# A change to a kernel

A Trainium2 kernel in raw Bass. Each change is traced through the code before it is run; then its result is given, and at the end why.

## The inputs

From the reference program:

~~~python
D_MODEL = 1024
BATCH = 1
SEQ = 256
DEPTH = 2
D_MIX = D_MODEL
D_A = D_MIX // 4
H_A = 4
HD_A = D_A // H_A
CHUNK = 128
D_B = D_MIX // 2
H_B = 4
DH_B = D_B // (2 * H_B)
D_C = D_MIX // 4
G_C = 4
GD_C = D_C // G_C
POOL_WINDOWS = (2, 4, 8, 16)
D_IN = 2 * D_A + 3 * D_B + D_C
Q_BLOCK = 128
NUM_BUCKETS = 32
MAX_EXACT = NUM_BUCKETS // 2
MAX_DISTANCE = 128
D_FF = 2816
N_EXPERTS = 8
TOP_K = 2
D_FF_EXPERT = 3584
N_DENSE = (DEPTH + 1) // 2
N_MOE = DEPTH // 2
ALPHA = (2 * DEPTH) ** 0.25
BETA = (8 * DEPTH) ** -0.25
EPS = 1e-5
F32 = jnp.float32
BRANCH_W = D_MODEL // 2
N_BRANCH = 3
NSA_HEADS = 8
NSA_GROUPS = 2
NSA_HPG = NSA_HEADS // NSA_GROUPS
NSA_DH = BRANCH_W // NSA_HEADS
NSA_KV = NSA_GROUPS * NSA_DH
CMP_BLOCK = 32
CMP_STRIDE = 16
CMP_HIDDEN = 2 * NSA_DH
SEL_BLOCK = 64
SEL_TOPK = 8
WINDOW = 512
RET_HEADS = 4
RET_DV = BRANCH_W // RET_HEADS
RET_DK = RET_DV // 2
RET_CHUNK = 128
ROPE_BASE = 10000.0
CONV_CH = BRANCH_W
CONV_WIDTH = 31
REL_BUCKETS = 32
def setup_inputs(seed=0):
    out = dict(first_inputs(seed))
    for name, value in second_inputs(seed + 1).items():
        if name != "x":
            out[name + "_2"] = value
    return out
def setup_inputs(seed=0):
    import zlib
    import numpy as np
    out = dict(_drawn_inputs(seed))
    spreads = {}
    factors = {'gmlp_bs': 6.241,
     'diff_subln_g': 4.886,
     'cmp_pe_k_2': 3.604,
     'ret_gn_2': 2.932,
     'conv_b_2': 2.988,
     'conv_ln_b_2': 6.472}
    for name, (base, spread) in spreads.items():
        noise = np.random.default_rng([zlib.crc32(name.encode()), seed]).standard_normal(out[name].shape)
        drawn = base * np.exp(spread * noise) if base else spread * noise
        out[name] = jnp.asarray(drawn.astype(out[name].dtype))
    for name, factor in factors.items():
        out[name] = (out[name] * factor).astype(out[name].dtype)
    return out
~~~

## The kernel

This version passes the check below. Parts that the changes do not touch are left out, as marked.

~~~python
import math
import numpy as np
import concourse.bass as bass
from concourse import mybir
from contextlib import ExitStack
F32 = mybir.dt.float32
F32R = mybir.dt.float32r
I32 = mybir.dt.int32
U32 = mybir.dt.uint32
ALU = mybir.AluOpType
ACT = mybir.ActivationFunctionType
AX = mybir.AxisListType
P = 128
SEQ, D = 256, 1024
TB = SEQ // P
# ... lines 16 to 18 left out
D_FF, N_EXP, D_FFE = 2816, 8, 3584
# ... lines 20 to 35 left out
EXPERT_LEAD, UNIT_LEAD = EXPERT_HIGHS - 1, EXPERT_HIGHS
REACH = SEQ + P
ALIGN = 512
CAP, FEW, THIN = P, P // 2, P // 4
MANY, LARGE = N_EXP // 2, 2
# ... lines 41 to 43 left out
assert SEQ <= (1 + FLAGS) * FEW and SEQ <= CAP + 2 * FEW and 2 * SEQ // (MANY + 1) <= 2 * FEW
# ... lines 45 to 94 left out
        used = [0] * len(spans)
        for n in range(count):
            open_ = [(self.last[i], i, free) for i, of in enumerate(spans) for a, b, free in of if a <= n < b]
            last, i, free = min(open_)
            used[i] += 1
            self.slot.append(i)
            self.free.append(max(last + 1, free))
            self.loads.append(used[i])
            self.last[i] = n
def layers2(first, end, free):
    return [(l * LAYER2 + first, l * LAYER2 + end, l * LAYER2 + free) for l in range(DEPTH)]
RAW1 = Ring(len(STREAM1), UNITS * [[(0, len(STREAM1), 0)]] + 3 * [[(LENT1, MIX1_AT, 0)]])
HIGH1 = Ring(len(STREAM1), (HIGHS + 2) * [[(0, len(STREAM1), 0)]] + 4 * [[(FF1_AT, MIX1_AT, 0)]])
RAW2 = Ring(len(STREAM2), UNITS * [[(0, len(STREAM2), 0)]] + [layers2(PROBS_DONE + 5, LAYER2, PROBS_DONE)])
HIGH2 = Ring(len(STREAM2), HIGHS * [[(0, len(STREAM2), 0)]] + [[(0, 10, 0)] + layers2(44, LAYER2 + 10, 0)]
             + [layers2(56, 78, 53)]
             + 2 * [[(0, 8, 0)] + layers2(MERGED, LAYER2 + 8, 0)])
PAIRS1 = sorted(range((UNITS + 1) // 2), key=lambda i: max(RAW1.last[2 * i:2 * i + 2]))
HIGH_PAIRS1 = sorted(range(HIGHS // 2), key=lambda i: max(HIGH1.last[2 * i:2 * i + 2]))
class Tally:
    def __init__(self):
        self.n = 0
    def take(self, k=1):
        self.n += k
        return self.n - k
class Signals:
    def __init__(self, sem, suffix=""):
        self.unit_loaded = [sem(f"unit_loaded{i}{suffix}") for i in range(UNITS + (1 if suffix else 3))]
        self.high_ready = sem("high_ready" + suffix)
        self.low_ready = sem("low_ready" + suffix)
        self.unit_done = sem("unit_done" + suffix)
        self.tile_full = sem("tile_full" + suffix)
        self.tile_evac = sem("tile_evac" + suffix)
        self.sum_full = sem("sum_full" + suffix)
        self.sum_evac = sem("sum_evac" + suffix)
        self.turned_high = sem("turned_high" + suffix)
        self.aux_full = sem("aux_full" + suffix)
        self.aux_evac = [sem(f"aux_evac{i}{suffix}") for i in range(4)]
        self.vec = sem("vec" + suffix)
        self.gated = sem("gated" + suffix)
        self.picked = sem("picked" + suffix)
class Counts:
    def __init__(self):
        self.unit, self.split, self.tile, self.full = Tally(), Tally(), Tally(), Tally()
        self.aux, self.gated, self.picked, self.own = (Tally() for _ in range(4))
        self.turned, self.silu, self.back = Tally(), Tally(), Tally()
        self.added = Tally()
        self.sums, self.summed, self.spare = Tally(), Tally(), Tally()
PARAMS1, PARAMS2, CMP2, TABLES2, FILLS = 1 + 9 * DEPTH, 4, 4, 4, 5
RING_FULL, CMP_LOAD_AT = UNITS - 1, 12
NORM_STAGE = [1, 2, 4, None, 5, 8, 9, 12, 13]
GAIN_ROW, GAIN_AFTER = [0, 0, 0, 0, 2, 0, 1, 2, 0], [None, 0, 1, 2, None, 4, 4, 4, 5]
EXPERT_CHUNKS, EXPERT_ROWS = EXPERT_COLS // 512, EXPERT_COLS // D
TILE_UNITS, BACK_UNITS = KC // EXPERT_CHUNKS, D_FFE // P // EXPERT_ROWS
MOE_UNITS = 2 * MOE_TILES * TILE_UNITS + BACK_UNITS
PAIRS, PAIR_UNITS = MOE_TILES // 2, 2 * TILE_UNITS
PAIRED, FIRST_UNITS = 2 * PAIRS * PAIR_UNITS, 2 * MOE_TILES * TILE_UNITS
assert FIRST_UNITS == 2 * BACK_UNITS
LAST_TILE = MOE_TILES - 1
TAIL_AT, SCATTER_AT, GATES_AT = 1, (3, 5), 7
CHOOSE_AT, GATHER_AT = 13, (18, 18, 20, 20, 22, 22, 24, 24)
GROUP = 4
# ... lines 157 to 163 stand in the diff
GAIN_OPEN = STEP_FIRST[LARGE + 2] + SCATTER_AT[1] + SCATTER_AT[1] // 2 + 2
GAIN_LENT = [(0, STEP_FIRST[LARGE], 1),
             (GAIN_OPEN + EXPERT_OWN, N_EXP * MOE_UNITS - MOE_UNITS // 2, GAIN_OPEN)]
# ... lines 167 to 182 stand in the diff
def gather_order(r):
    return (0, 2, 4, 6) if all(map(unsplit, gathered_lots(r))) else (0, 2, 4, 6, 1, 3, 5, 7)
def bank_lots(r, i):
    return [lot for lot in gathered_lots(r) if i == 0 or not unsplit(lot)]
def gathered_lots(r):
    return [lot for q in gathered_by(r) for lot in lots(q)]
def stationary(lot):
    at, cols = lot[0:2]
    first = at - cols if at < 2 * FEW else at
    return slice(first, first + P)
def gather_columns(lots_):
    first, end = min(lot[0] for lot in lots_), max(lot[0] + lot[1] for lot in lots_)
    if end <= P:
        return slice(0, P)
    return slice(first, max(end, first + P))
def outputs_before(r):
    return sum(1 if few(q) else 3 if q == LARGE else 2 for q in range(r))
def column_of(r):
    return r if r >= N_EXP else MANY + r // 2 if r % 2 else r // 2
def step_units(s):
    if s > N_EXP:
        return [(s - 1, m) for m in range(MOE_UNITS)]
    units = []
    for i in range(FIRST_UNITS):
        if s < N_EXP:
            units.append((s, i))
        if s > 0:
            units += [(r, FIRST_UNITS + k) for r, k in backs_after(s, i)]
    return units
def split_units():
    return [n for n, (r, _) in enumerate(EXPERT_STREAM) if not few(r)]
def large_units():
    at = [n for n, (r, _) in enumerate(EXPERT_STREAM) if r == LARGE]
    assert [EXPERT_STREAM[n][1] for n in at] == list(range(MOE_UNITS))
    return at
def backs_of(s):
    return [] if s < LARGE else [0, 1] if s == LARGE else [s - 1]
def backs_after(s, i):
    if i == FIRST_UNITS - 1:
        units = [BACK_UNITS - 2, BACK_UNITS - 1]
    else:
        units = [i // 2 - 2, i // 2 - 1] if i >= GROUP and i % GROUP == 0 else []
    return [(r, k) for r in backs_of(s) for k in units]
def scattered_at(r, i, late):
    if late is None or r == LARGE:
        return []
    own = [(late, scatter_at(r).index(i))] if i in scatter_at(r) else []
    return own + ([(0, FIRST_SCATTER_AT.index(i))] if r == LARGE + 1 and i in FIRST_SCATTER_AT else [])
def thins_around(r, i):
    if r == LARGE - 1:
        return ([0, 1, 2], []) if i == FIRST_UNITS - 2 else ([], [])
    if r == LARGE + 1:
        return ([FIRST_UNITS + i // 2 - 1, FIRST_UNITS + i // 2], []) if i % GROUP == 2 else ([], [])
    if r != LARGE or i % GROUP and i != 1:
        return [], []
    if i < GROUP:
        return ([3, 4], []) if i == 1 else ([], [])
    return [i + 1, i + 2], [n for n in (i + 3, i + 4) if n < FIRST_UNITS]
def tail_at(s):
    return FEW_TAIL_AT if few(s) else TAIL_AT
def gates_at(s):
    return FEW_GATES_AT if few(s) else GATES_AT
def scatter_at(r):
    return (2, 3) if r == LARGE else FEW_SCATTER_AT if few(r) else SCATTER_AT
def first_place(r, i):
    if r == LARGE:
        m, k = divmod(i % (2 * TILE_UNITS), TILE_UNITS)
        return [i // (2 * TILE_UNITS)], m, k, [m]
    if i < PAIRED:
        pair, at = divmod(i, 2 * PAIR_UNITS)
        m, k = divmod(at, PAIR_UNITS)
        banks = [m] if few(r) else [2 * m, 2 * m + 1]
        return [2 * pair, 2 * pair + 1], m, k, banks
    m, k = divmod(i - PAIRED, TILE_UNITS)
    return [LAST_TILE], m, k, [m if few(r) else 2 * m]
def closes(r, i):
    return first_place(r, i)[2] == (PAIR_UNITS if r != LARGE and i < PAIRED else TILE_UNITS) - 1
def gathers_within(r):
    return gathers(r) and r < N_EXP - 1
def turned_after(r, i):
    if r == LARGE:
        return [i // 4 - 1] if i >= 5 and i % 4 == 1 else []
    if few(r):
        return [i // 4 - 2] if i >= 8 and i % 8 == 0 else []
    return [i // 4 - 2, i // 4 - 1] if i >= 9 and i % 8 == 1 else []
# ... lines 268 to 278 stand in the diff
        if s == N_EXP - 1:
            eng.wait_ge(routed, 2)
            active = [eng.value_load(extra[0:1, j:j + 1], min_val=0, max_val=1) for j in range(EXTRA)]
            if ids:
                named += [eng.value_load(extra[0:1, EXTRA + j:EXTRA + j + 1], min_val=0, max_val=N_EXP - 1)
                          for j in range(EXTRA)]
        body(s, named)
    def further(j):
        if j < EXTRA:
            with eng.If(active[j]):
                body(N_EXP + 1 + j, named)
                further(j + 1)
    further(0)
EXPERT_STREAM = [unit for s in range(N_EXP + 1) for unit in step_units(s)]
def wait(eng, sem, value):
    if not isinstance(value, int) or value > 0:
        eng.wait_ge(sem, value)
def build(nc, A, out):
    ctx = ExitStack()
    with ctx:
        def sb(name, shape, dt=F32, where=ctx):
            return where.enter_context(nc.sbuf_tensor(name, shape, dt))
        def shared(name, shape, where=ctx):
            with ExitStack() as first:
                plain = sb(name, shape, F32, first)
            return plain, sb(name + "_parts", shape, F32R, where)
        def sem(name):
            return ctx.enter_context(nc.semaphore(name))
        units_, units_low = shared("units", [P, (UNITS + 1) * 1024])
        high_ = sb("high", [P, HIGHS * 1024], F32R)
        def part(v, i, cols=1024):
            return v[:, i * cols:(i + 1) * cols]
        ring, lows, highs = ([part(v, i) for i in range(n)]
                             for v, n in ((units_, UNITS + 1), (units_low, UNITS + 1), (high_, HIGHS)))
        x, x_low = shared("x_sb", [P, TB, D])
        nat, nat_parts = shared("nat", [P, TB, D])
        acts = sb("acts", [P, 2, KC, SEQ], F32R)
        act_t = [acts[:, i, :, :] for i in range(2)]
        acc = sb("acc", [P, TB, D])
        zbuf, zparts = shared("zbuf", [P, 8192])
        z = zbuf[:, :].rearrange("p (t b n) -> p t b n", t=8, b=TB)
        def hidden_parts(chunks):
            return [zparts[:, i * chunks * SEQ:(i + 1) * chunks * SEQ].rearrange("p (c t) -> p c t", t=SEQ)
                    for i in range(2)]
        hid1_t, hid2_t = hidden_parts(12), hidden_parts(16)
        gbuf, gparts = shared("gbuf", [P, 5120])
        hs = gbuf[:, 0:2048].rearrange("p (i b n) -> p i b n", i=2, b=TB)
        hu = gbuf[:, 2048:4096].rearrange("p (i b n) -> p i b n", i=2, b=TB)
        br_high = gparts[:, 0:3072].rearrange("p (r c t) -> p r c t", r=3, c=4)
        br_low = [zparts[:, t * 1024:(t + 1) * 1024].rearrange("p (c t) -> p c t", t=SEQ)
                  for t in (7, 4, 5)]
        br_t = [[br_high[:, r, :, :], br_low[r]] for r in range(3)]
        cmp_w1 = gbuf[:, 0:4096].rearrange("p (k l f) -> p k l f", k=2, l=CMP_BLOCK // 2)
        q_buf, q_parts = shared("q_buf", [P, 8 * SEQ])
        k_buf, k_parts = shared("k_buf", [P, 8 * SEQ])
        q_t, k_t = (v[0:64, :].rearrange("p (h t) -> p h t", h=8) for v in (q_buf, k_buf))
        sc, sc_parts = shared("sc", [P, 2, 2, SEQ])
        p_t = part(units_, UNITS).rearrange("p (i n) -> p i n", i=2)
        gain, gain_parts = shared("gain", [P, 3, D])
        bias2, bias2_parts = shared("bias2", [P, NSA_H, SEQ])
        consts = sb("consts_sb", [P, 768 + NSA_H])
        ident, triu, before, iota = (consts[:, i * P:(i + 1) * P] for i in range(4))
# ... lines 341 to 356 left out
        with one:
# ... lines 358 to 383 left out
            rank, gates = (by_round[:, i * TB:(i + 1) * TB, :] for i in range(2))
# ... lines 385 to 394 left out
        gathered_few = [params[:, i * 512:i * 512 + KC * FEW].rearrange("p (c n) -> p c n", n=FEW) for i in range(3)]
# ... lines 396 to 416 left out
        def selection(r):
            return sel_first if r == 0 else sel_t if few(r) else sel_whole
# ... lines 419 to 423 left out
        def hidden_few(r):
            first = 4096 if r == 0 else 0
            return zbuf[:, first:first + D_FFE].rearrange("p (c n) -> p c n", n=CAP)[:, :, 0:FEW]
# ... lines 427 to 440 left out
        def silu_of(r, t):
            if few(r):
                return hs_e[:, (t // 2 + (r != LARGE + 1)) % 2, 0:512 if t < LAST_TILE else 256]
            return hs_e[:, (t + (r == LARGE)) % 2, :]
        def turned_few(r, t, bank):
            chunks = 4 if t < LAST_TILE else 2
            dst = hidden_few(r)[:, 4 * t:4 * t + 2 * chunks, :].rearrange("p (h j) s -> p h j s", h=2)
            return dst, bank[:, 0:chunks * P].rearrange("p (j h n) -> p h j n", h=2, n=FEW)
# ... lines 449 to 528 left out
        S = Signals(sem)
# ... lines 530 to 593 left out
        def expert_unit(sig_, n):
            return n - len(STREAM1) if sig_ is S else -1
# ... lines 596 to 602 left out
        def led_to(sig_, n):
            m = expert_unit(sig_, n)
            own = [of for of in split_at if of > m][:EXPERT_LEAD]
            return n + max([1] + [of - m for of in own if of - m <= UNIT_LEAD])
        def slot(sig_, n):
# ... lines 608 to 611 left out
            where, raw, low = (RAW1, ring1, lows1) if sig_ is S else (RAW2, ring, lows)
            k = where.slot[n]
            return raw[k], low[k], sig_.unit_loaded[k], where.loads[n]
        def done_for_load(sig_, n):
# ... lines 616 to 623 left out
            return (RAW1 if sig_ is S else RAW2).free[n]
        def high_slot(sig_, n):
# ... lines 626 to 628 left out
            return highs1[HIGH1.slot[n]] if sig_ is S else highs2[HIGH2.slot[n]]
        def done_for_high(sig_, n):
# ... lines 631 to 635 left out
            return (HIGH1 if sig_ is S else HIGH2).free[n]
# ... lines 637 to 644 left out
        def _(sp):
            C = Counts()
            def unit(sig_, dst, src, n=None):
                if n is None:
                    n = C.unit.take()
                wait(sp, sig_.unit_done, done_for_load(sig_, n))
                if sig_ is S and n == LENT1:
# ... lines 652 to 676 left out
            def expert_part(r, e, m, n=None):
                w1, w3, w2 = matrices(e)
                if m < PAIRED and r != LARGE:
# ... lines 680 to 694 left out
            def expert(s, named):
                for r, m in step_units(s)[EXPERT_FIRST if s == 0 else 0:]:
                    expert_part(r, 0 if r == 0 else named[r - 1], m)
                if s == 0:
                    sp.wait_ge(order_ready, 1)
                    at = 2 * EXTRA
                    named.extend(sp.value_load(extra[0:1, at + k:at + k + 1], min_val=0, max_val=N_EXP - 1)
                                 for k in [column_of(q) - 1 for q in range(1, N_EXP)])
# ... lines 703 to 808 left out
        def _(pe):
# ... lines 810 to 872 left out
            def wide(units, lhs, between={}, first=0, tail=0, entry=None, early={}):
                banks, weights, both = sum_banks(), [], (0, 1)
                order = [(k, b, both) for b in range(TB) for k in range(first)]
                order += [(k, b, both) for k in range(first, units - tail) for b in range(TB)]
                order += [(k, b, (h,)) for b in range(TB) for h in both for k in range(units - tail, units)]
                turned = {}
                if entry:
                    src, stage = entry
                    turned[0] = turned_at[src is x, stage, 0]
                for k, b, hs_ in order:
                    if entry and (k, b) == (first - 1, 0):
                        turned[1] = turned_at[src is x, stage, 1] = C.aux.n
# ... lines 885 to 906 left out
            def turn(sources, bank=None):
                if bank is None:
# ... lines 909 to 913 left out
            def turn_half(src, b, h, stage=None, bank=None):
                if stage is not None:
# ... lines 916 to 920 left out
            def early_halves(src, stage, left0, left1):
                def first_half():
                    turned_at[src is x, stage, 0] = C.aux.n
                    turn_half(src, 0, 0, stage)
                return {left0: first_half, left1: lambda: turn_half(src, 0, 1, stage)}
            def turn_first(src, stage):
                turned_at[src is x, stage, 0] = C.aux.n
# ... lines 928 to 939 left out
            def enter(src, stage, turned=False):
                weights, chunks = [], 2
                if not turned:
                    turned_at[src is x, stage, 0] = C.aux.n
# ... lines 944 to 946 left out
                for b in range(TB):
                    bank = tile_bank()
                    for k in range(KC // chunks):
# ... lines 950 to 952 left out
                        if k % 2 == 0:
                            evacuated(turned_at[src is x, stage, b] + k // 2)
# ... lines 955 to 962 left out
                        elif k == KC // chunks - 2:
                            turned_at[src is x, stage, 1] = C.aux.n
                            turn_half(src, 1, 0, stage)
            def hidden_layer(src, stage, parts, matrices, turn_hidden, hid_t, last_tail, early):
                enter(src, stage, True)
                entered = True
                for part in parts:
# ... lines 970 to 979 left out
                    wide(sum(width for _, width in part) // P, block_of(hid_t), {
                        0: in_by(turned - TB), 2: lambda: turn_hidden(t, width), 4 * (t - 1): in_by(turned),
                        4 * t: aux_done}, tail=last_tail if part is parts[-1] else 0,
                        early=early if part is parts[-1] else {})
# ... lines 984 to 996 left out
            for l in range(DEPTH):
# ... lines 998 to 1098 left out
                for u in range(UNITS1):
                    if u + 2 < UNITS1:
                        scores(u + 2)
                    turned(u)
                    if u > 0:
                        values(u - 1)
                    between(u)
                values(UNITS1 - 1)
                if l == 0:
                    assert C.aux.n == MIXED1
                turn_first(nat, 3 * l)
                wide(KC, lhs_act, first=BLOCK0_UNITS, tail=TAIL_OUT1, entry=(nat, 3 * l),
                     early=early_halves(x, 1 + 3 * l, 2, 0))
                if l == 0:
                    def turn_hidden(t, width):
                        pe.wait_ge(S.gated, C.gated.take() + 1)
                        turned_at["hidden", C.gated.n] = C.aux.n
                        for b in range(TB):
                            turn([hs[:, t % 2, b, i * P:(i + 1) * P] for i in range(width // P)])
                    hidden_layer(x, 1, FF_PARTS, 2, turn_hidden, hid1_t, TAIL_FF1, early_halves(x, 2, 4, 2))
                else:
                    assert scored_at[1, UNITS1 - 1] + 1 == SCORED1
                    def route(bank, b, half_):
                        evacuated(turned_at[True, 4, b] + half_)
                        for c in range(4 * half_, 4 * half_ + 4):
                            for i, part in enumerate(lhs_act(c, b)):
                                mm = nc.tensor.matmul(bank[:, 0:P], part, router_row[:, c * 16:c * 16 + P],
                                                      start=(c == 0 and i == 0), stop=(c == KC - 1 and i == 1))
                        return mm
                    keep_busy(4, sums_at[-1])
                    pe.wait_ge(router_ready, 1)
                    turned_at[True, 4, 1] = C.aux.n
                    keep_busy(1, sums_at[-1])
                    turn_half(x, 1, 0, 4)
                    second, bank = aux_bank(), aux_bank()
                    route(bank, 0, 0)
                    turn_half(x, 1, 1, 4, second)
                    route(bank, 0, 1).then_inc(S.aux_full, 1)
                    bank = aux_bank()
                    route(bank, 1, 0)
                    route(bank, 1, 1).then_inc(S.aux_full, 1)
                    keep_busy(2)
                    pe.wait_ge(rank_parts, 2)
                    pe.wait_ge(route_mask, 1)
                    bank = aux_bank()
                    for to, parts in enumerate([[(before_r, 0)], [(ones_r, 0), (before_r, 1)], [(ones_r, 0), (ones_r, 1)]]):
                        for i, (m, b) in enumerate(parts):
                            mm = nc.tensor.matmul(bank[:, to * 8:to * 8 + 8], m, mask[:, b, :],
                                                  start=(i == 0), stop=(i == len(parts) - 1))
                    mm.then_inc(S.aux_full, 1)
                    keep_busy(3)
                    def gather_bank(bank, part, chosen, lots_, j, rest=None):
                        columns = gather_columns(lots_)
                        width = columns.stop - columns.start
                        both = [slice(lot[0], lot[0] + lot[1]) for lot in lots_ if rest is not None and unsplit(lot)]
                        for i in range(2):
                            at = slice((2 * j + i) * P, (2 * j + i + 1) * P)
                            for b in range(TB):
                                mm = nc.tensor.matmul(bank[:, i * width:(i + 1) * width], part[:, b, at],
                                                      chosen[:, b, columns], start=(b == 0),
                                                      stop=(b == TB - 1 and not both))
                            for own in both:
# ... lines 1161 to 1167 stand in the diff
                        wait(pe, spare_evac[n % 2], n // 2)
                        return spare[n % 2]
                    def spare_done(*name):
                        n = spare_at[name]
                        pe.wait_ge(spare_evac[n % 2], n // 2 + 1)
                    def gather(r, k):
                        if k == gather_order(r)[0]:
                            pe.wait_ge(S.picked, C.picked.take() + 1)
                            if r == 0:
                                pe.wait_ge(x_split, TB)
                        j, i = divmod(k, 2)
                        bank = spare_bank("gathered", r, k)
                        gather_bank(bank, x_parts[i], sel_parts, bank_lots(r, i), j, x_parts[1]).then_inc(spare_full, 1)
                    def turn_gates(r):
                        for lot in lots(r):
                            bank = spare_bank("gates", r, lot[2])
                            rows_, col = stationary(lot), lot[2]
                            for b in range(TB):
                                nc.tensor.transpose(bank[:, b * P:(b + 1) * P], sel[:, b, rows_], ident)
                            for b in range(TB):
                                weights = (gate_of if r == 0 else gates)[:, b, col:col + 1]
                                mm = nc.tensor.matmul(bank[:, SEQ:SEQ + 1], sel[:, b, rows_], weights,
                                                      start=(b == 0), stop=(b == TB - 1))
                            mm.then_inc(spare_full, 1)
                    def scatter_bank(bank, r, b, h):
                        if few(r):
                            rows_ = slice(h * FEW, (h + 1) * FEW)
                            nc.tensor.matmul(bank[:, :], selection(r)[rows_, b, :], ye_parts(r)[0][rows_, :], start=True, stop=False,
                                             tile_position=(h * FEW, 0))
                            return nc.tensor.matmul(bank[:, :], selection(r)[rows_, b, :], ye_parts(r)[1][rows_, :], start=False,
                                                    stop=True, tile_position=(h * FEW, 0))
                        parts = [(sel_whole, ye)] + ([(sel_large, large_ye)] if r == LARGE else [])
                        at = slice(h * 512, (h + 1) * 512)
                        for i, (rows_, y) in enumerate(parts):
                            mm = nc.tensor.matmul(bank[:, :], rows_[:, b, :], y[:, at], start=i == 0,
                                                  stop=i == len(parts) - 1)
                        return mm
                    def scatter(r, b):
                        pe.wait_ge(ye_ready, outputs_before(r + 1))
                        for h in range(2):
                            bank = spare_bank("scattered", r, b, h)
                            scatter_bank(bank, r, b, h).then_inc(spare_full, 1)
                    def turn_tile(r, t):
                        pe.wait_ge(S.gated, C.gated.take() + 1)
                        bank, silu = spare_bank("turned", r, t), silu_of(r, t)
                        for i in range(silu.shape[1] // P):
                            mm = nc.tensor.transpose(bank[:, i * P:(i + 1) * P], silu[:, i * P:(i + 1) * P], ident)
                        mm.then_inc(spare_full, 1)
                    def turn_raw(t):
                        pe.wait_ge(thin_raw_ready, 2 * (t + 1))
                        for m in range(2):
                            bank = spare_bank("raw", t, m)
                            for c in range(4):
                                at = slice(c * P, (c + 1) * P)
                                mm = nc.tensor.transpose(bank[:, at], thin_raw[m][:, at], ident)
                            mm.then_inc(spare_full, 1)
                    held, gated_before, last_spare = {}, C.gated.n, []
                    def take_bank(n, taken_out, value):
                        if n in held:
                            pe.wait_ge(*held[n])
                        held[n] = taken_out, value
                    def raw_unit():
# ... lines 1230 to 1233 left out
                    def few_tiles(bank, width, lhs, weights, start, stop):
                        for h in range(2):
                            mm = nc.tensor.matmul(bank[h * FEW:(h + 1) * FEW, 0:width], lhs,
                                                  weights[:, h * width:(h + 1) * width], start=start, stop=stop,
                                                  tile_position=(0, h * FEW))
# ... lines 1239 to 1245 left out
                    def thin_unit(i):
                        weights, _, loaded, loads = slot(S, len(STREAM1) + large_at[i])
                        pe.wait_ge(loaded, 16 * loads)
                        if i < FIRST_UNITS:
                            (t,), m, k, _ = first_place(LARGE, i)
                            if i == 0:
                                spare_done("gathered", LARGE - 1, 4)
                                spare_done("gathered", LARGE - 1, 6)
# ... lines 1254 to 1258 left out
                        else:
                            k = i - FIRST_UNITS
                            if k == 0:
                                take_bank(2, ye_ready, outputs_before(LARGE) + 1)
# ... lines 1263 to 1269 left out
                    def first_unit(r, i):
# ... lines 1271 to 1279 left out
                        if few(r):
# ... lines 1281 to 1297 left out
                    def hidden_done(r, t):
                        spare_done("turned", r, t // 2 * 2 if few(r) else t)
                    def back_unit(r, k):
                        out_first = outputs_before(r) + (1 if r == LARGE else 0)
                        if k == 0:
                            for h in range(1 if few(r) else 2):
# ... lines 1304 to 1307 left out
                        if few(r):
# ... lines 1309 to 1325 left out
                    def first_matrices(r, back, late):
                        arrived = C.aux.n - 4
                        for i in range(FIRST_UNITS):
# ... lines 1329 to 1339 left out
                            for q, k in backs_after(r, i) if back is not None else []:
# ... lines 1341 to 1343 left out
                            if i == tail_at(r) and back is not None:
# ... lines 1345 to 1355 left out
                    def second_matrix(r, late):
                        for k in range(BACK_UNITS):
# ... lines 1358 to 1360 left out
                            if k in BACK_SCATTER and late is not None:
# ... lines 1362 to 1390 left out
            for l in range(DEPTH):
# ... lines 1392 to 1430 left out
                def score_parts(dst, h, b, keys_twice, keys_low):
                    both = q_s[:, h, b * P:(b + 1) * P]
                    nc.tensor.matmul(dst, both, keys_twice, start=True, stop=False)
                    return nc.tensor.matmul(dst, both, keys_low, start=False, stop=True)
# ... lines 1435 to 1599 left out
        def _(act):
# ... lines 1601 to 1623 left out
            def evac(dst, closes, func=ACT.Copy, width=512, scale=1.0, also=None, units=None):
                n = C.tile.take()
                if closes:
                    act.wait_ge(SG[0].unit_done, C.unit.n if units is None else units)
# ... lines 1628 to 1700 left out
            for l in range(DEPTH):
# ... lines 1702 to 1724 left out
                if l == 0:
                    highs_entered(True, 1)
                    tiles_, done = sum(map(len, FF_PARTS)), 0
                    for part in FF_PARTS:
# ... lines 1729 to 1738 left out
                        used(back - 2, SEAM1 if part is FF_PARTS[-1] else HIGHS - 1)
                else:
# ... lines 1741 to 1760 left out
                    def spare_in(*name):
                        n = spare_at[name]
                        act.wait_ge(spare_full, n + 1)
                        return spare[n % 2], spare_evac[n % 2]
                    def gathered_in(r, k):
                        j, i = divmod(k, 2)
                        bank, evacuated = spare_in("gathered", r, k)
# ... lines 1768 to 1772 left out
                    def gates_in(r):
                        for lot in lots(r):
                            rows_, g = ((selection(r), gate_many) if lot[3] else (selection(r), gate_few(r)) if few(r)
                                        else (sel_large, gate_large))
                            bank, evacuated = spare_in("gates", r, lot[2])
# ... lines 1778 to 1790 left out
                    def tile_in(r, t):
                        bank, evacuated = spare_in("turned", r, t)
                        if few(r):
# ... lines 1794 to 1810 left out
                    def first_matrices(r, back, late):
                        for i in range(FIRST_UNITS):
                            if few(r):
# ... lines 1814 to 1817 left out
                            if closes(r, i) and not (r != LARGE and turned_after(r, i)):
                                tiles_out(r, i)
                            if back is not None:
                                if few(r):
# ... lines 1822 to 1824 left out
                            if r == LARGE and i % 4 < 2:
                                thin_out(i // 4, i % 4)
                            if i == tail_at(r) and back is not None:
# ... lines 1828 to 1834 left out
                            if closes(r, i) and r != LARGE and turned_after(r, i):
# ... lines 1836 to 1838 left out
                            if few(r):
                                used(0)
                        for q in backs_of(r) if back is not None else []:
# ... lines 1842 to 1848 left out
                    def back_out(r):
                        if r == LARGE:
                            act.wait_ge(thin_done, MOE_UNITS)
                            act.wait_ge(large_cleared, 1)
                            for h in range(2):
                                rows_ = slice(h * FEW, (h + 1) * FEW)
# ... lines 1855 to 1857 left out
                        if few(r):
# ... lines 1859 to 1888 left out
            for l in range(DEPTH):
# ... lines 1890 to 1976 left out
                for part in FF2_PARTS:
# ... lines 1978 to 1985 left out
                    used(sum(width for _, width in part) // P - 2, SEAM2 if part is FF2_PARTS[-1] else HIGHS - 1)
# ... lines 1987 to 1992 left out
        def _(pool):
# ... lines 1994 to 1997 left out
            def load_gain(norm):
                g, l, b = gains[norm]
                last_use = GAIN_AFTER[norm]
                if last_use is not None:
                    pool.wait_ge(nat_ready, 4 * NORM_STAGE[last_use] + 4)
                pool.dma_start(gain[:, GAIN_ROW[norm], :], row(A[g] if l is None else A[g][l], D)).then_inc(gain_loaded[GAIN_ROW[norm]], 16)
                if b is not None:
# ... lines 2005 to 2039 left out
        def _(dve):
# ... lines 2041 to 2045 left out
            def step(ins):
                n = C.own.take()
# ... lines 2048 to 2129 left out
            def standardise(dst, src, eps, signal=None):
# ... lines 2131 to 2134 left out
                if signal is None:
# ... lines 2136 to 2138 left out
            def gain_in(norm):
                loads = sum(1 if gains[n][2] is None else 2 for n in range(norm + 1) if GAIN_ROW[n] == GAIN_ROW[norm])
# ... lines 2141 to 2159 left out
            def normal_block(b, src, answer, then=None):
                dve.wait_ge(rstd_ready, answer)
                for h in range(2):
# ... lines 2163 to 2167 left out
                    if then is None:
# ... lines 2169 to 2262 left out
            for l in range(DEPTH):
# ... lines 2264 to 2340 left out
                def banks_of(u):
# ... lines 2342 to 2355 left out
                    if u == LINEAR_AT:
                        both = [P, TB, 2, 64]
                        for i in range(2):
# ... lines 2359 to 2361 left out
                            evac(V.tensor_tensor(groups, bank[:, 0:256].rearrange("p (b g n) -> p b g n", b=TB, g=2),
                                                 scale.unsqueeze(1).broadcast_to(both), ALU.mult))
# ... lines 2364 to 2491 left out
            def find_order():
# ... lines 2493 to 2505 left out
                large = column_of(LARGE)
                V.tensor_copy(gates[:, :, ROUNDS:ROUNDS + 1], gates[:, :, large:large + 1])
                step(V.tensor_scalar(rank[:, :, ROUNDS:ROUNDS + 1], rank[:, :, large:large + 1], float(-CAP), None,
                                     ALU.add))
            def find_extra():
                rows, flags = 2 * TB + 1, [P, TB, FLAGS, N_EXP]
                for m in range(FLAGS):
                    V.memset(caps[:, m, 0:1], float(FEW + m * FEW))
                    V.memset(caps[:, m, 1:MANY], float(CAP + m * FEW))
                    V.memset(caps[:, m, MANY:N_EXP], float(FEW + m * FEW))
                large = column_of(LARGE)
# ... lines 2517 to 2537 left out
                V.tensor_copy(by_flag[:, TB:2 * TB], gates[:, :, 0:N_EXP].unsqueeze(2).broadcast_to(flags))
# ... lines 2539 to 2547 left out
                V.tensor_copy(gates[:, :, N_EXP:ROUNDS], extra_of[:, TB:2 * TB, :])
# ... lines 2549 to 2567 left out
            def spare_in(*name):
                n = spare_at[name]
                dve.wait_ge(spare_full, n + 1)
                return spare[n % 2], spare_evac[n % 2]
            def add_spare(r, b):
                for h in range(2):
                    y = acc[:, b, h * 512:(h + 1) * 512]
                    bank, evacuated_ = spare_in("scattered", r, b, h)
                    V.tensor_tensor(y, y, bank[:, :], ALU.add).then_inc(evacuated_, 1)
            def tile_in(r, t):
                if not few(r):
                    bank, evacuated_ = spare_in("turned", r, t)
                    high, low = hidden_many(t)
                    dve.wait_ge(S.turned_high, C.turned.take() + 1)
                    V.tensor_tensor(low, bank[:, :].rearrange("p (c n) -> p c n", n=CAP), high,
                                    ALU.subtract).then_inc(evacuated_, 1)
            def add_parts(t):
                banks = [spare_in("raw", t, m) for m in range(2)]
                for m, (bank, evacuated_) in enumerate(banks):
                    V.tensor_reduce(thin_products[:, m], bank[:, :].rearrange("p (c i n) -> p c n i", c=4, n=THIN), AX.X,
                                    ALU.add).then_inc(evacuated_, 1)
                n = spare_at["raw", t, 1]
                dve.wait_ge(spare_evac[n % 2], n // 2 + 1)
                dve.wait_ge(thin_silu, C.added.take() + 1)
                V.tensor_tensor(thin_hidden[:, 4 * t:4 * t + 4, :], thin_products[:, 0], thin_products[:, 1],
                                ALU.mult).then_inc(thin_added, 1)
            def back_low(r):
                dve.wait_ge(ye_high_ready, C.back.take() + 1)
                V.scalar_tensor_tensor(ye_parts(r)[1], banks_of_out[out_bank(r, 0)][:, :], gate_few(r), ye_parts(r)[0],
                                       ALU.mult, ALU.subtract).then_inc(ye_ready, 1)
            def gate_hidden(r, t, bank):
                dve.wait_ge(silu_ready, C.silu.take() + 1)
                width = silu_of(r, t).shape[1]
                silu = in_order(silu_of(r, t))
                V.tensor_tensor(silu, silu, pairs_of(tiles[bank], width), ALU.mult).then_inc(S.gated, 1)
            def split_x(b):
                dve.wait_ge(x_high_ready, b + 1)
                V.tensor_tensor(x_low[:, b, :], x[:, b, :], x_high[:, b, :], ALU.subtract).then_inc(x_split, 1)
            def first_matrices(r, back, late):
                for i in range(FIRST_UNITS):
                    if few(r):
                        C.unit.take()
                    else:
                        passed(1)
                    tiles_, m, _, banks = first_place(r, i)
                    if closes(r, i) and m == 1:
                        dve.wait_ge(S.unit_done, C.unit.n)
                        for t, bank in zip(tiles_, banks):
                            gate_hidden(r, t, bank)
                    if back is not None:
                        if few(r):
                            C.unit.take(len(backs_after(r, i)))
                        else:
                            passed(len(backs_after(r, i)))
                    if i == tail_at(r) and back is not None:
                        tile_in(back, LAST_TILE)
                    for q, b in scattered_at(r, i, late):
                        add_spare(q, b)
                    for t in turned_after(r, i):
                        tile_in(r, t)
                    for t in added_after(r, i):
                        add_parts(t)
                    if few(r):
                        passed(0)
                    if r == 0 and i == 3:
                        step(V.tensor_scalar(acc[:, :, :], x[:, :, :], ALPHA, None, ALU.mult))
                    if r == 0 and i in (7, 15):
                        split_x((i - 7) // 8)
                    if r == 0 and i == 11:
                        find_order()
                    if r == LARGE and i == 11:
                        find_extra()
                    if r == LARGE + 1 and i == 0:
                        V.memset(large_ye, 0.0).then_inc(large_cleared, 1)
                    if i == choose_at(r) and gathers_within(r):
                        choose(gathered_lots(r), rank)
                for q in backs_of(r) if back is not None else []:
                    if few(q):
                        back_low(q)
            def second_matrix(r, late):
                for k in range(BACK_UNITS):
                    passed(1)
                    if k == TAIL_AT:
                        tile_in(r, LAST_TILE)
                    if k in BACK_SCATTER and late is not None:
                        add_spare(late, BACK_SCATTER.index(k))
                back_low(r)
            def expert(s, _):
                if s < N_EXP:
                    first_matrices(s, s - 1 if s > 0 else None, s - 2 if s > 1 else None)
                elif s == N_EXP:
                    second_matrix(N_EXP - 1, N_EXP - 2)
                else:
                    limit[0] = C.unit.n + MOE_UNITS
                    choose(lots(s - 1), rank)
                    first_matrices(s - 1, None, s - 2)
                    second_matrix(s - 1, None)
            assert C.aux.n == AUX1
            choose(lots(0), rank_of)
            assert C.unit.n == len(STREAM1)
            split(len(STREAM1) + EXPERT_LEAD - 1)
            C.aux.take(4)
            split(len(STREAM1) + EXPERT_LEAD)
            rounds(dve, expert, route_mask, extra)
            C, SG[0], STREAM[0] = Counts(), S2, STREAM2
            gain_in(3)
            gain_in(4)
            add_back(0)
            read_back()
            answer = ask_moments(0, acc)
            add_back(1)
            read_back()
            V.memset(small[:, 21:22], 0.0).then_inc(params_used, 1)
            normal_block(0, acc, answer, 4)
            next_units(2)
            block_in(0)
            answer = ask_moments(1, acc)
            next_units()
            normal_block(1, acc, answer, 4)
            half_in(1, 0)
            next_units(ENTRY2 - 1)
            half_in(1, 1)
            row_scales()
            next_units(ENTRY2)
            for l in range(DEPTH):
                t0 = C.tile.n
                C.tile.n += 2 * len(ORDER2)
                def evicted(t):
                    dve.wait_ge(S2.tile_evac, t0 + 2 * (ORDER2.index(t) + 1))
                used(KC // 2)
                for v in c_t:
                    ins = V.memset(v, 0.0)
                step(ins)
                used((EARLY2 - 1) * KC // 2)
                fills = iter(zip(FILL2, TAPS_FILL))
                dve.wait_ge(layer_loaded, 16 * PARAMS2 * (l + 1))
                turn_in(taps[:, :, :])
                bank = aux_in()
                for k in range(2):
                    V.tensor_copy(c_t[k][0:64, 2, 0:CMP_BLOCK], bank[0:64, k * 32:(k + 1) * 32])
# ... lines 2708 to 2718 left out
                def taps_on(n):
                    for _ in range(n):
# ... lines 2721 to 2730 left out
                        else:
                            C.own.n += 1
                            tapped.append(C.own.n)
# ... lines 2734 to 3043 left out
~~~

## The check

Each version is built for the chip and then run in the instruction-level simulator with its race detector on. The run must end, and the outputs must be finite and agree with the reference within bounds. A version can fail by a data race, a semaphore race, a deadlock, NaN or inf, wrong values, a read of memory that it has not written, or a refusal by the build. The simulator fills memory that was never written with NaN and refuses most reads of bytes that still belong to an earlier tile. The race detector takes semaphore waits and drains, with what follows from them, as order. Queue order serves between TensorE's matmuls and transposes, except in the row-tile case below; on another engine it does not order a compute instruction's write after an earlier compute instruction's read, whatever the distance. It also counts as data races, when nothing orders them, two engines on one PSUM bank and 32-partition quadrant, reads included; two matmuls from different row tiles of one tiling mode into one bank and quadrant; and two Pool instructions in which different Q7 cores both read or both write the same 16 partitions, the cores being counted from each operand's start partition. A wait on an engine's compute instruction covers its earlier compute instructions. Most reads of SBUF or PSUM bytes last written under another tensor's name are refused, padding included.

## Change 1, to the kernel above

~~~diff
--- before.py
+++ after.py
@@ -157,7 +157,6 @@
 FEW_TAIL_AT, FEW_SCATTER_AT, FEW_GATES_AT = GROUP, (GROUP, 2 * GROUP), 2 * GROUP
 FIRST_SCATTER_AT = (3 * GROUP, 4 * GROUP)
 FEW_CHOOSE_AT, FEW_GATHER_AT = 10, (12, 12, 16, 16, 20, 20, 24, 24)
-LARGE_CHOOSE_AT, LARGE_GATHER_AT = 9, (11, 12, 15, 16, 19, 20, 23, 24)
 BACK_SCATTER = (4, 6)
 STEP_UNITS = [FIRST_UNITS, FIRST_UNITS, FIRST_UNITS + 2 * BACK_UNITS] + (N_EXP - 3) * [MOE_UNITS] + [BACK_UNITS]
 STEP_FIRST = [sum(STEP_UNITS[:i]) for i in range(N_EXP + 2)]
@@ -167,16 +166,16 @@
 EXPERTS = Ring(ROUNDS * MOE_UNITS, (EXPERT_OWN + 1) * [[(0, ROUNDS * MOE_UNITS, 0)]] + [GAIN_LENT])
 GAIN_FREE = 1 + EXPERTS.last[EXPERT_OWN + 1]
 def gathers(r):
-    return r <= LARGE or few(r) and r != N_EXP - 1
+    return few(r) and r != N_EXP - 1
 def gathered_by(r):
     if not gathers(r):
         return []
-    return [r] if r >= N_EXP else [r + 1] if r <= LARGE else [r + 1, r + 2]
+    return [r] if r >= N_EXP else [r + 1] if r == 0 else [r + 1, r + 2]
 def few(r):
     return r % 2 == 1 or r == 0 or r >= N_EXP
 def lots(r):
     if few(r):
-        return [(4 * FEW, FEW, column_of(r), False, 1) if r >= N_EXP else (FEW, FEW, column_of(r), False, 2 if r == 0 else int(r == LARGE + 3))]
+        return [(4 * FEW, FEW, column_of(r), False, 1) if r >= N_EXP else (FEW, FEW, column_of(r), False, 2 if r == 0 else r // 2 % 2)]
     return [(2 * FEW, CAP, column_of(r), True, 0)] + ([(4 * FEW, THIN, ROUNDS, False, 1)] if r == LARGE else [])
 def unsplit(lot):
     return not lot[3]
@@ -268,11 +267,11 @@
 def added_after(r, i):
     return [i // 4] if r == LARGE and i % 4 == 2 else []
 def gather_at(r):
-    return LARGE_GATHER_AT if r == LARGE else GATHER_AT if r == 0 else FEW_GATHER_AT if few(r) else GATHER_AT
+    return GATHER_AT if r == 0 else FEW_GATHER_AT if few(r) else GATHER_AT
 def gathered_at(r, i):
     return [k for at, k in zip(gather_at(r), gather_order(r)) if at == i] if gathers_within(r) else []
 def choose_at(r):
-    return LARGE_CHOOSE_AT if r == LARGE else CHOOSE_AT + 2 if r == 0 else FEW_CHOOSE_AT if few(r) else CHOOSE_AT
+    return CHOOSE_AT + 2 if r == 0 else FEW_CHOOSE_AT if few(r) else CHOOSE_AT
 def rounds(eng, body, routed, extra, ids=False):
     named = []
     for s in range(N_EXP + 1):
@@ -1161,7 +1160,7 @@
                                 first = i * width + own.start - columns.start
                                 for b in range(TB):
                                     mm = nc.tensor.matmul(bank[:, first:first + own.stop - own.start], rest[:, b, at],
-                                                          chosen[:, b, own], start=False, stop=(b == TB - 1))
+                                                          chosen[:, b, own], start=False, stop=(b == TB - 1 and own is both[-1]))
                         return mm
                     def spare_bank(*name):
                         n = spare_at[name] = C.spare.take()
~~~

### Trace

1. The hunks, in order.
 - `LARGE_CHOOSE_AT, LARGE_GATHER_AT` are removed.
 - `gathers` drops round 2, and `gathered_by` makes round 1 gather `[2, 3]`.
 - The fifth field of a few-lot becomes `r // 2 % 2` in place of `int(r == LARGE + 3)`.
 - `gather_at` and `choose_at` lose their LARGE arms.
 - `gather_bank` sets `stop` only on the last unsplit lot.
 - The buffers concerned are `sel`, the two spare PSUM banks, `spare_full`/`spare_evac`, and `gathered_few[0..2]` in `params`.

2. Removed names: does any printed line still use them? `gather_at` and `choose_at` were the printed users, and both are edited. `gathers_within(2)` is now false, so `gathered_at(2, i)` is empty and `choose` is not called in round 2. The DVE `choose` and the PE wait on `S.picked` both go through the same predicates, so the counts drop together.

3. Gather schedule by hand.
 - Before: 0→[1], 1→[2], 2→[3], 3→[4,5], 5→[6,7].
 - After: 0→[1], 1→[2,3], 2→[], 3→[4,5], 5→[6,7].
 - Every round from 1 to 7 is still gathered once. Extras still gather themselves.

4. Bank width for round 1. `gathered_lots(1)` is (128,128,split), (256,32,unsplit,1) and (64,64,unsplit,·). `gather_columns` gives first 64 and end 288, so width 224. Two halves are 448 fp32 columns, or 1792 bytes, which is inside one 2 KiB bank. For odd `k`, `bank_lots` keeps only the whole lot: 128..256, width 128. This fits.

5. Accumulation. For an even `k`, `both` = [256..288, 64..128]. The first two matmuls cover 224 columns with `start` at b = 0. Then each unsplit lot adds its rest at `first = i*224 + own.start - 64`: 192 for the thin lot and 0 for the few-lot. The second half's `start` clears the bank's bits, but half 0 is complete by then. The Trainium skill's PSUM page says that clearing touches bits and not data, and that `last_mm` has no observable effect. The new `stop` condition therefore alters no sum.

6. Does `choose` in round 1 overwrite selection columns still needed? Round 3's lot takes `sel` columns 64..128, which round 1 owned. Round 1 turns its gates at unit 8 (`FEW_GATES_AT`) and `choose_at(1)` is 10. Round 3 already did this against round 5 with the same numbers. Inside round 2, `turn_gates` reads 128..256 and 256..384. Nothing chooses in round 2, so columns 64..128 stay for round 3's gates. This closes at the line `FEW_CHOOSE_AT, FEW_GATHER_AT = 10, ...`, as far as the printed lines go.

7. Gather order in round 1: lots are mixed, so the order is (0,2,4,6,1,3,5,7) at units 12,12,16,16,20,20,24,24, as before. `spare_done("gathered", LARGE - 1, 4)` and `6` still name existing gathers and precede thin unit 0, which runs at unit 30 of round 1. The named slots exist.

8. The fifth field. It takes the values 0, 1 and 2 for few-lots, and `gathered_few` is a list of three buffers, each [P, 8, 64]. The field therefore reads as the buffer index. The evacuating lines of `gathered_in` are left out.
 - Before: round 0→2, 1→0, thin lot of round 2→1, 3→0, 5→1, 7→0, extras→1.
 - Lifetimes in that plan: round 1 reads buffer 0. In round 2, round 3's data lands in the released buffer 0. Round 3 reads 0 while round 5 fills 1. No two live lots share an index.

9. After: 1→0, 3→1, 5→0, 7→1, and the thin lot, on an unedited line, is still `(4 * FEW, THIN, ROUNDS, False, 1)`. Is buffer 1 free for round 3 when it is gathered? Round 1 now gathers both at once, from the same PSUM bank. If the fifth field names the thin lot's buffer too, thin needs [P, 8, 32] of buffer 1 and round 3 needs the full [P, 8, 64] of buffer 1. Both are live: `thins_around(1, 30)` runs thin units 0..2 at the end of round 1, `thins_around(2, ·)` runs the rest of the first-matrix units in round 2, and round 3 reads its tokens after that. One 64-wide buffer cannot hold 64 + 32 columns. Whichever copy is written second would then destroy 32 columns of the other for every chunk.

10. Could the later writer be ordered so that both survive? No: both lots come out of one bank per `k`, before thin unit 0, and no later gather refills buffer 1 for round 3, since `gathers(2)` is false. The contents would be finite tokens of another expert's choice, so no NaN arises from this. The two copies would come from the same gather on one engine ahead of the reads. If the omitted evacuation puts the thin lot somewhere not named by the fifth field, the clash disappears.

11. Remaining indices. 5→0 is written in round 3, after round 1 released buffer 0. 7→1 is written in round 5, after round 3 released buffer 1. Extras at 1 follow round 7, now in the same buffer. The order of that write after round 7's PE reads lies in omitted lines. The wait in `first_matrices` for the gather of round 3 is omitted also.

12. Weighing. The widths, the stops and the selection columns close. The one collision found on printed lines is index 1 shared by round 2's thin lot and round 3's lot, both gathered in round 1. If the thin lot's copy also goes to buffer 1, it holds on every schedule and swaps token columns. The reserve is that the copies' destinations are not printed. The forecast is wrong values.

Verdict before the run: it gives wrong values (chance of passing: 30 in 100).

### Result

The version failed with a data race.

~~~text
RaceCondition: Single-core race (core 0)
READ(sc_parts) without proper synchronization with prior op WRITE(sc_parts) which is DVE instruction #599, but this READ is only synchronized with DVE instructions through #593.
Prior Instruction I-20557 : DVE TensorScalarPtr out=[dt.float32r@sc_parts_set:[[1024, 128], [1, 128]]] in=[dt.float32@consts_sb_set+384:[[776, 128], [0, 2], [1, 64]], dt.float32@by_round_set+5:[[70, 128], [1, 1]]] op0=AluOpType.is_equal reverse0=False op1=AluOpType.bypass reverse1=False apply_transpose=False is_tensor_scalar_addr=False is_scalar_tensor_tensor=False is_tensor_tensor_scan=False negate_second_output=False 
Current Instruction I-6149 :  PE Matmult wait:S[spare_evac1]>=4 out=[dt.float32@aux3_set:[[512, 128], [1, 128]]] in=[dt.float32@consts_sb_set:[[776, 128], [1, 128]], dt.float32@sc_parts_set:[[1024, 128], [1, 128]]] start_tensor_calc=True stop_tensor_calc=True is_transpose=True tile_size=(128, 128) tile_position=(0, 0) 
~~~

## Trying a fix

The race is new. PE reads `sel` columns 0..128 in `turn_gates(1)`, whose `stationary` slice is `slice(0, P)`. DVE #599 writes them from `by_round` column 5, which is `column_of(3)`. PE is synchronized only through #593. Gathering `[2, 3]` in round 1 makes `choose` at unit 10 overwrite these columns. DVE's last printed wait on PE there is for unit 7. PE turns the gates at `FEW_GATES_AT`, 8, and no `add_spare` wait follows because `late` is None. The repair must put `choose` after the gate reads. A `spare_full` wait does this and leaves the schedule alone. Step 9's clash is mended too, should the thin lot also use buffer 1: rounds 1 and 3 and the thin lot are live together, so round 3 takes buffer 2, last named by round 0.

~~~diff
--- before.py
+++ after.py
@@ -176,5 +176,5 @@
 def lots(r):
     if few(r):
-        return [(4 * FEW, FEW, column_of(r), False, 1) if r >= N_EXP else (FEW, FEW, column_of(r), False, 2 if r == 0 else r // 2 % 2)]
+        return [(4 * FEW, FEW, column_of(r), False, 1) if r >= N_EXP else (FEW, FEW, column_of(r), False, 2 if r in (0, LARGE + 1) else r // 2 % 2)]
     return [(2 * FEW, CAP, column_of(r), True, 0)] + ([(4 * FEW, THIN, ROUNDS, False, 1)] if r == LARGE else [])
 def unsplit(lot):
@@ -2640,4 +2640,6 @@
                         V.memset(large_ye, 0.0).then_inc(large_cleared, 1)
                     if i == choose_at(r) and gathers_within(r):
+                        if r == LARGE - 1:
+                            dve.wait_ge(spare_full, spare_at["gates", r, column_of(r)] + 1)
                         choose(gathered_lots(r), rank)
                 for q in backs_of(r) if back is not None else []:
~~~

The last gate matmul raises `spare_full` after both transposes, so the new wait orders all these reads before the overwrite. Its increments come from PE in order, and PE reaches unit 8 without DVE's unit 10, so neither a semaphore race nor a deadlock is expected. Buffer 2 is idle after round 0 on printed lines, but an omitted view of `params` may reuse it. Omitted evacuation waits may also assume the old gather plan. These risks weigh about as much as success. Chance of passing: 55 in 100.

The patched version passed the check.

The run confirms that the `spare_full` wait and the buffer hunk pass together; the patched version was not run on a chip. The wait cures the fault: `choose` now follows the gate reads, giving up DVE's freedom to run ahead there. The buffer hunk was tested alone by no run, so "Step 9's clash is mended too" is unproven: it guesses at left-out readers and evacuation lines. PE's place for the gates is also left out.

## Why change 1 failed

The rule is the check's: queue order on each of two engines orders nothing between them, so a rewrite needs a semaphore wait behind the other engine's last read. Before the change, round 1 chose only round 2's lots, from column 128 up, and round 3 was chosen in round 2, after DVE's later `unit_done` waits of round 1. A chip can be harmed: engines run in parallel, ordered only by semaphores, so round 1's gates could be formed from round 3's selection (not run).

The trace in hindsight. Step 6 reached the right buffer and dropped it. It said "Round 3 already did this against round 5 with the same numbers" and compared unit 8 with unit 10 as though the unit numbers of two engines gave an order.

The printed code separates the rounds: `expert` passes `s - 2 if s > 1 else None` as `late`, so round 3 runs `add_spare`, with its `spare_full` wait, at unit 8, while round 1 has none. Whether that wait also covers round 3's gates turns on PE lines that are left out. In few rounds the printed `unit_done` waits come only when a pair or the last tile closes (units 7, 15, 23 and 27). Step 6 also took the overwritten range as 64..128; the message shows 0..128. Step 12 repeats the error where it says that the selection columns close.

Steps 9 and 10 made a buffer clash the forecast with no printed reader of the fifth field. No run shown bears the clash out: the failing run stopped at the race, and the patched version moved round 3's buffer together with the wait. Unit 30 in steps 7 and 9 should be 26, since `FIRST_UNITS` is 28.

To carry over. When a selection is rewritten in an earlier round, find what orders the rewrite after the other engine's last read there, a semaphore wait on the writing engine or an order that follows from other waits; unit numbers on two engines, or a later round with extra waits, give no such order.
